# A change to a kernel

A Trainium2 kernel in raw Bass. Each change is traced through the code before it is run; then its result is given, and at the end why.

## The inputs

From the reference program:

~~~python
D_MODEL = 2048
BATCH = 1
SEQ = 512
DEPTH = 2
DEC_BATCH = 1
DEC_SEQ = 32
PAST_LEN = 512
CHUNK = 64
Q_BLOCK = 128
N_ATT_LAYERS = (DEPTH + 1) // 2
N_POOL_LAYERS = DEPTH // 2
H_A = 8
DQK = 64
DV_A = 2 * DQK
W_A = H_A * DV_A
H_B = 8
Q_LORA = 512
KV_LORA = 512
NOPE_DIM = 128
ROPE_DIM = 64
V_DIM = 128
W_B = H_B * V_DIM
ROPE_THETA = 10000.0
W_ATT = W_A + W_B
ATT_SPLITS = [W_A, 2 * W_A, 3 * W_A, 3 * W_A + Q_LORA, 3 * W_A + Q_LORA + KV_LORA,
              3 * W_A + Q_LORA + KV_LORA + ROPE_DIM]
IN_ATT = 3 * W_A + Q_LORA + KV_LORA + ROPE_DIM + W_ATT
POOL_WINDOWS = (2, 4, 8, 16)
N_POOL_GROUPS = 4
W_C = D_MODEL
POOL_GW = W_C // N_POOL_GROUPS
POOL_STATE = max(POOL_WINDOWS) - 1
EPS = 1e-6
SUBLN_EPS = 1e-5
NEG_INF = -1e30
DIFF_SCALE = DQK ** -0.5
MLA_SCALE = (NOPE_DIM + ROPE_DIM) ** -0.5
kernel_name = "chunk_causal_diffattn_mla_pool_stream_step"
~~~

The reference program's inputs, by name, type and shape:

~~~text
x_prompt: float32 [1, 512, 2048]
x_sample: float32 [1, 32, 2048]
c_prompt: float32 [1, 2048]
c_sample: float32 [1, 2048]
cache_diff_k: float32 [1, 1, 512, 8, 128]
cache_diff_v: float32 [1, 1, 512, 8, 128]
cache_mla_ckv: float32 [1, 1, 512, 512]
cache_mla_kpe: float32 [1, 1, 512, 64]
state_pool: float32 [1, 1, 15, 2048]
g_norm: float32 [2, 2048]
w_ada: float32 [2, 2048, 6144]
b_ada: float32 [2, 6144]
w_in_att: float32 [1, 2048, 6208]
w_out_att: float32 [1, 2048, 2048]
lam_q1: float32 [1, 64]
lam_k1: float32 [1, 64]
lam_q2: float32 [1, 64]
lam_k2: float32 [1, 64]
g_subln: float32 [1, 128]
g_qa: float32 [1, 512]
w_uq: float32 [1, 512, 8, 128]
w_uqr: float32 [1, 512, 8, 64]
w_uk: float32 [1, 512, 8, 128]
w_uv: float32 [1, 512, 8, 128]
g_kva: float32 [1, 512]
w_in_pool: float32 [1, 2048, 4096]
w_grp_pool: float32 [1, 4, 512, 512]
scale_pool: float32 [1, 2048]
w_out_pool: float32 [1, 2048, 2048]
g_final: float32 [2048]
~~~

## The kernel

This version passes the check below. Parts that the changes do not touch are left out, as marked.

~~~python
from contextlib import ExitStack
import math
import numpy as np
import concourse.bass as bass
from concourse import mybir
F32 = mybir.dt.float32
F32R = mybir.dt.float32r
ALU = mybir.AluOpType
ACT = mybir.ActivationFunctionType
AX = mybir.AxisListType
P = 128
D = 2048
KT = D // P
NP, NS = 512, 32
R = NP + NS
HALF = R // 2
PAST = 512
HEADS = 8
QT = NP // P
KTS = PAST // P + 1
SKEYS = PAST + NS
LORA = 512
LT = LORA // P
ZT = 32
ZQ, ZK, ZV = 8, 16, 24
GT = 16
ADA_PE = 20
# ... lines 28 to 33 left out
DIFF_SCALE = DQK ** -0.5
MLA_SCALE = (128 + 64) ** -0.5
# ... lines 36 to 39 left out
G_KPE = ADA_PE
# ... lines 41 to 44 left out
G_PIN = G_O2 + KT
G_GRP = G_PIN + 2 * KT
# ... lines 47 to 57 left out
        self.sem, self.base, self.k, self.t, self.per = sem, 0, 0, None, 0
# ... lines 59 to 67 left out
def program(nc, xT, cT, cB, w_ada_pe, w_ada_dve, bada, gnorm, w_kpe, w_z, w_gate, w_out, w_pin, w_grp, w_pout,
# ... lines 69 to 72 left out
    g_scr = nc.dram_tensor("gate_scratch", (GT, P, R), F32, kind="Internal").ap()
# ... lines 74 to 76 left out
    with keep:
        def sb(name, shape, dt=F32, scope=keep):
            return scope.enter_context(nc.sbuf_tensor(name, shape, dt))
        def sem(name):
            return keep.enter_context(nc.semaphore(name))
# ... lines 82 to 101 left out
        over_h = ExitStack()
        w_early = sb("w_early", [P, 2, D], scope=over_h)
        over_h.close()
        h_hi = sb("h_hi", [P, KT, R], F32R)
        h_lo = sb("h_lo", [P, KT, R], F32R)
        over_raw = ExitStack()
        kn_hi0 = sb("kn_hi0", [P, 2, NP], F32R, over_raw)
        kn_lo0 = sb("kn_lo0", [P, 2, NP], F32R, over_raw)
# ... lines 110 to 115 stand in the diff
        sb("half_raw1", [P, D // 2], scope=over_half)
        vr_lo = sb("vr_lo", [P, 2, QT, P], F32R, over_half)
        over_half.close()
        w_raw = sb("w_raw", [P, 2, D])
        kpe = sb("kpe", [P, R])
# ... lines 121 to 125 left out
        id_t = sb("id_t", [P, P])
# ... lines 127 to 144 left out
        PS = keep.enter_context(nc.psum_tensor("banks", [P, 8, 512], F32))
# ... lines 146 to 148 left out
        rows = lambda ap: ap.rearrange("p (a r) -> p a r", a=2)
# ... lines 150 to 161 left out
        cond_b = sb("cond_b", [P, 2, D], scope=ada_stack)
# ... lines 163 to 180 left out
        ckT = sb("ckT", [P, LT, R], scope=mla)
        qls = sb("qls", [P, LT, HEADS, NS], scope=mla)
        qps = sb("qps", [P, HEADS, NS], scope=mla)
# ... lines 184 to 212 left out
        early.close()
# ... lines 214 to 217 left out
        vb_his, vb_los = (vb_hi0, vb_hi1), (vb_lo0, vb_lo1)
        ml_samp = ExitStack()
# ... lines 220 to 236 stand in the diff
        ptd_lo = sb("ptd_lo", [P, 2, QT, NP], F32R, dif)
        vrs = sb("vrs", [NS, HEADS, P], scope=dif)
# ... lines 239 to 269 left out
        condb_in = sem("condb_in")
# ... lines 271 to 274 left out
        cond_ready = sem("cond_ready"); mod_ready = sem("mod_ready"); condb_ready = sem("condb_ready")
        adr_used = sem("adr_used")
        split_ready = sem("split_ready")
        mm_done = sem("mm_done")
# ... lines 279 to 281 left out
        xn_ready = sem("xn_ready"); hf_ready = sem("hf_ready"); h_ready = sem("h_ready")
# ... lines 283 to 285 left out
        lam_sum = sem("lam_sum")
# ... lines 287 to 293 stand in the diff
        wr_in = sem("wr_in"); wv_in = sem("wv_in"); wkT_in = sem("wkT_in"); sg_in = sem("sg_in")
        kp_hi = sem("kp_hi"); kp_lo = sem("kp_lo")
        ml_item = sem("ml_item"); ml_hi = sem("ml_hi"); ml_ev = sem("ml_ev")
        ml_qpe = sem("ml_qpe"); ml_qs_hi = sem("ml_qs_hi"); ml_qs = sem("ml_qs")
        ml_score = sem("ml_score"); ml_max = sem("ml_max"); ml_exp = sem("ml_exp"); ml_norm = sem("ml_norm")
        ml_tr = sem("ml_tr"); ml_pt_hi = sem("ml_pt_hi"); ml_pt = sem("ml_pt"); ml_pv = sem("ml_pv")
# ... lines 300 to 306 stand in the diff
        df_hi = sem("df_hi"); df_lo = sem("df_lo")
# ... lines 308 to 325 left out
        def vchain(dve, ins):
            dve.wait_ge(dve_step, dv.inc(ins))
        def pairs(ap):
            return ap.rearrange("(t s) p n -> s t p n", s=2)
        def tile_of(pair, s, t):
            return pair[s, bass.ds(t, 1)].rearrange("t p n -> p (t n)")
# ... lines 332 to 335 left out
        def lower_h0(eng, k):
            eng.wait_ge(hf_ready, k + 1)
            for c, r in GROUP_ROWS:
                ins = eng.scalar_tensor_tensor(out=h_lo[:, k, r], in0=x[:, k, r], scalar=mod[:, c, k:k + 1],
                                               in1=h_hi[:, k, r].bitcast(F32), op0=ALU.add, op1=ALU.subtract)
# ... lines 341 to 346 stand in the diff
        def item_bank(t, k):
# ... lines 348 to 384 left out
        wz2, wg2, wo2, wp2, wy2 = (pairs(a) for a in (w_z, w_gate, w_out, w_pin, w_pout))
# ... lines 386 to 389 left out
        def _(sp):
            sp.dma_start(cond_t[:], cT).then_inc(cond_in, 16)
            def load_w(src, slot, ready=None):
                if ready is not None:
                    sp.wait_ge(split_ready, ready)
                sp.dma_start(w_raw[:, slot], src).then_inc(raw_in[slot], 16)
# ... lines 396 to 439 left out
            def load_sg(t):
                sp.dma_start(sg[:], g_scr[HEADS + 2 * t:HEADS + 2 * t + 2].rearrange("h p r -> p h r")).then_inc(sg_in, 16)
            for t in range(HEADS // 2):
# ... lines 443 to 450 left out
                if t >= 3:
                    sp.wait_ge(ml_fin, 2 * (t - 2) + 1)
# ... lines 453 to 464 left out
                if t == 0:
                    sp.wait_ge(mm_done, G_OUT)
# ... lines 467 to 486 stand in the diff
                sp.dma_start(qd[:, s], z_out[ZQ + h, :, 0:NP]).then_inc(qk_in[s], 16)
# ... lines 488 to 498 left out
            def load_half(src, g):
                sp.wait_ge(split_ready, g - G_KPE)
                sp.dma_start(w_raw[:, g % 2, 0:D // 2], src).then_inc(raw_in[g % 2], 16)
            def load_x_half(n):
# ... lines 503 to 508 stand in the diff
            sp.wait_ge(latent_out, 32)
            for z0, dst in ((ZQ, qds), (ZK, kds)):
                sp.dma_start(dst[:], z_out[z0:z0 + HEADS, :, NP:R].rearrange("h p r -> p h r")).then_inc(new_in, 16)
# ... lines 512 to 536 left out
            sp.dma_start(cond_b[:], cB.to_broadcast((P, 2 * D)).rearrange("p (a d) -> p a d", a=2)).then_inc(condb_in, 16)
# ... lines 538 to 546 left out
            with sp.Fori(0, KT // 2 - 1) as t:
                for s in range(2):
                    sp.wait_ge(split_ready, 2 * t + 2 + G_O2 - G_KPE + s)
                    sp.dma_start(w_raw[:, (G_O2 + s) % 2, 0:D // 2],
                                 tile_of(wo2, s, t + 1)[:, 0:D // 2]).then_inc(raw_in[(G_O2 + s) % 2], 16)
            with sp.Fori(0, KT // 2) as t:
                for s in range(2):
                    load_w(tile_of(wp2, s, t), (G_PIN + s) % 2, 2 * t + G_PIN - G_KPE + s)
                for s in range(2):
                    sp.wait_ge(adr_used, 2 * t + (ADA_P0 + ADA_P1 + s))
                    sp.dma_start(w_adr[:, 1], tile_of(wd2, s, t + (ADA_P0 + ADA_P1) // 2)).then_inc(adr_in[s], 16)
            with sp.Fori(KT // 2, KT) as t:
                for s in range(2):
                    load_w(tile_of(wp2, s, t), (G_PIN + s) % 2, 2 * t + G_PIN - G_KPE + s)
            sp.wait_ge(adr_used, ADA_P0 + ADA_P1 + KT)
            for g in range(2):
                load_w(w_grp[g], (G_GRP + g) % 2, G_GRP - G_KPE + g)
            for g in range(4):
# ... lines 565 to 568 left out
                load_w(w_grp[g + 2] if g < 2 else w_pout[g - 2], (G_GRP + g) % 2, G_GRP + 2 - G_KPE + g)
# ... lines 570 to 584 left out
        def _(pool):
# ... lines 586 to 593 left out
            for a, lat in enumerate((cq, ckT)):
                for c in range(LT):
                    dst = lat_sum[:, a] if c == 0 else lat_sq[:]
# ... lines 597 to 619 left out
        def _(pe):
            def small(out, lhsT, rhs, start, stop):
                return pe.matmul(out, lhsT, rhs, start=start, stop=stop)
# ... lines 623 to 638 left out
            def tile_products(slot, k, first, last):
                ks = slice(k * P, (k + 1) * P)
                for i, (w, h) in enumerate(((w_hi, h_hi), (w_hi, h_lo), (w_lo, h_hi))):
                    for a in range(2):
                        m = small(PS[:, 2 * slot + a, 0:HALF], w[:, slot, ks], h[:, k, a * HALF:(a + 1) * HALF],
                                  first and i == 0, last and i == 2)
                return m
# ... lines 646 to 656 left out
            def first_tile(ks):
                if ks[0] == 0:
                    big_wait(G_KPE)
                for k in ks:
# ... lines 661 to 670 stand in the diff
                pe.wait_ge(split_ready, twice_t + (g - G_KPE + 2))
                pe.wait_ge(acc_free[g % 2], t + turn_of(g))
            def big_loop(g0, first, end):
                with pe.Fori(first, end) as t:
                    for s in range(2):
                        big_wait(g0 + s, 2 * t, t)
                        big_tile((g0 + s) % 2)
# ... lines 678 to 755 left out
            def scores(w):
# ... lines 757 to 766 left out
                dst = PS[:, w % 2, 0:n]
# ... lines 768 to 773 left out
            def turn(w):
# ... lines 775 to 778 left out
                if w >= 2:
                    pe.wait_ge(ml_pt, w - 1)
                for j in range(i + 1):
                    m = pe.transpose(PS[:, 4 + w % 2, j * P:(j + 1) * P], px[:, w % 3, j * P:(j + 1) * P], id_t[:])
                m.then_inc(ml_tr, 1)
            def weighted(dst, v_hi, v_lo, p_hi, p_lo):
                for j in range(QT):
                    for n, (v, p) in enumerate(((v_hi, p_hi), (v_lo, p_hi), (v_hi, p_lo))):
                        m = small(dst[:, P * j:NP], v(j), p[:, j, P * j:NP], j == 0 and n == 0, j == QT - 1 and n == 2)
                return m
            def values(h):
                t, s = divmod(h, 2)
                es = slice(s * P, (s + 1) * P)
                pe.wait_ge(ml_pt, 4 * h + 4)
                pe.wait_ge(ml_ev, ITEMS * t + I_V + 2)
                if h >= 2:
# ... lines 795 to 800 stand in the diff
                    pe.wait_ge(acc_free[0], turn_of(G_OUT + G_OUT % 2))
                    for a in range(2):
                        m = small(PS[:, a, 0:HALF], swap_t[:], kpe[:, a * HALF:(a + 1) * HALF], True, True)
                    m.then_inc(kp_swap, 1)
            for w in range(ML_UNITS + LAG + 1):
                if w < ML_UNITS:
                    scores(w)
                if LAG <= w < ML_UNITS + LAG:
                    turn(w - LAG)
                if w >= LAG + 4 and (w - LAG) % 4 == 0:
                    values((w - LAG) // 4 - 1)
# ... lines 812 to 857 stand in the diff
                m = pe.transpose(PS[0:NS, 2 + h // 4, (h % 4) * P:(h % 4 + 1) * P], vds[:, h, :], id_t[:])
# ... lines 859 to 897 left out
            def d_values_in(h):
                bank = job_bank("v", h)
# ... lines 900 to 904 left out
            def d_turn(w):
                h, i = d_unit(w)
                bank = job_bank("t", w)
# ... lines 908 to 924 left out
            def d_sample_values(t):
                pe.wait_ge(df_tev, tev_count("t", 9 * t + 8))
                pe.wait_ge(vc_in, 32 * t + 32)
                bank = job_bank("s", t)
                bank_wait("s", t)
                for s in range(2):
                    for j in range(KTS):
                        last = j == KTS - 1
# ... lines 933 to 998 left out
            m.then_inc(mm_done, 1)
            def diff_half(g, twice_t=0, t=0):
# ... lines 1001 to 1003 left out
                m.then_inc(mm_done, 1)
            pe.wait_ge(df_scaled, HEADS)
            diff_half(G_O2 + 1)
            with pe.Fori(1, KT // 2) as t:
                for s in range(2):
                    diff_half(G_O2 + s, 2 * t, t)
# ... lines 1010 to 1016 stand in the diff
                pe.wait_ge(split_ready, G_GRP + g - G_KPE + 2)
                d_hi, d_lo = d_halves[g]
                for n in range(4):
                    if g == 0 and n < 2:
                        pe.wait_ge(acc_free[n], turn_of(G_GRP + (G_GRP + n) % 2))
# ... lines 1022 to 1048 left out
        def _(act):
# ... lines 1050 to 1066 left out
            def affine1():
                with act.Fori(0, KT // 4) as t:
                    for s in range(4):
                        act.wait_ge(xn_ready, 4 * t + (KT + s + 1))
                        for c, r in GROUP_ROWS:
                            ins = act.activation(at(h_hi, 4 * t + s)[:, r], scaled_x[s][:, r], ACT.Identity,
                                                 bias=mod[:, c, bass.ds(4 * t + (3 * KT + s), 1)])
# ... lines 1074 to 1080 left out
            for c in range(CHUNKS):
# ... lines 1082 to 1084 left out
                for q in range(4):
                    m = PE_MOD[c] + q
                    ins = act.activation(mod[:, :, m], PS[:, 3, 2 * (4 * c + q):2 * (4 * c + q) + 2], ACT.Identity,
                                         bias=bada_t[:, m:m + 1])
# ... lines 1089 to 1107 left out
            def store_loop(g0, first, end, func, out2, base, ada=None):
                with act.Fori(first, end) as t:
                    for s in range(2):
                        if ada is not None:
                            load_ada(t, s, ada + s)
                        slot = (g0 + s) % 2
# ... lines 1114 to 1166 left out
            for w in range(ML_UNITS + LAG + 1):
                if w < ML_UNITS:
                    n = P * (unit(w % 8)[1] + 1)
                    if w >= 3:
                        act.wait_ge(ml_tr, w - 2)
                    act.wait_ge(ml_max, w + 1)
                    act.activation(px[:, w % 3, 0:n], PS[:, w % 2, 0:n], ACT.Exp, bias=st[:, 1, w:w + 1],
                                   scale=MLA_SCALE, accum_out=st[:, 2, w:w + 1]).then_inc(ml_exp, 1)
                if LAG <= w < ML_UNITS + LAG:
                    v = w - LAG
                    s, i = unit(v % 8)
                    act.wait_ge(ml_tr, v + 1)
                    act.activation(pt_hi[:, s, 0:i + 1, P * i:P * i + P],
                                   PS[:, 4 + v % 2, 0:P * (i + 1)].rearrange("p (j q) -> p j q", q=P),
                                   ACT.Copy).then_inc(ml_pt_hi, 1)
# ... lines 1182 to 1199 stand in the diff
                if h >= 2:
                    act.wait_ge(df_score, d_last(h - 2) + 1)
                act.activation(qd_hi[:, s], qd[:, s], ACT.Copy).then_inc(df_hi, 1)
                act.activation(kd_hi[:, s], kd[:, s], ACT.Copy).then_inc(df_hi, 1)
            def half_hi(g, t2=0, t=0):
                act.wait_ge(raw_in[g % 2], 16 * t + 16 * (g // 2 + 1 - ADA_PE // 2))
                act.wait_ge(mm_done, t2 + (g - 1))
                act.activation(half_slots(g)[0], w_raw[:, g % 2, 0:D // 2], ACT.Copy).then_inc(w_upper, 1)
# ... lines 1208 to 1210 left out
            def evict_half(n):
                g = G_OUT + n
                act.wait_ge(mm_done, g + 1)
                if n >= 2:
                    act.wait_ge(x1_added, n - 1)
                for bank, cols, r, c in parts(R):
                    ins = act.activation(y_half[n % 2][:, r], PS[:, 6 + bank, cols], ACT.Identity,
                                         scale=mod[:, c, 2 * KT + n:2 * KT + n + 1])
# ... lines 1219 to 1227 left out
            for w in range(D_UNITS + DLAG + 1):
                if w % 3 == 0 and w:
                    evict_half(w // 3 - 1)
                if w < D_UNITS:
                    h, i = d_unit(w)
                    act.wait_ge(df_max, w + 1)
                    if i is None:
                        if w >= 9:
                            act.wait_ge(df_tr, w - 8)
                        act.activation(rows(pxds[:]), PS[:, 2 * (w % 2):2 * (w % 2) + 2, 0:HALF], ACT.Exp, bias=std[:, w, 1:2],
                                       scale=DIFF_SCALE, accum_out=std[:, w, 2:3]).then_inc(df_exp, 1)
                    else:
# ... lines 1240 to 1242 left out
                        for e in range(2):
                            ins = act.activation(pxd[:, w % 3, e, 0:n], PS[:, 2 * (w % 2) + e, 0:n], ACT.Exp,
                                                 bias=std[:, w, 2 + e:3 + e], scale=DIFF_SCALE,
                                                 accum_out=std[:, w, 4 + e:5 + e])
# ... lines 1247 to 1252 left out
                if 1 <= w <= D_UNITS:
# ... lines 1254 to 1256 left out
                    if i is not None:
                        n = P * (i + 1)
                        act.activation(pxd[:, v % 3, 1, 0:n], pxd[:, v % 3, 1, 0:n], ACT.Copy,
                                       scale=std[:, v, 0:1]).then_inc(df_p2, 1)
# ... lines 1261 to 1310 left out
            def gated(t, g0, n, gate_tile, ada=None, halves=False):
                for s in range(2):
                    if ada is not None:
                        load_ada(t, s, ada + s)
                    slot = (g0 + s) % 2
                    act.wait_ge(mm_done, 2 * t + (g0 + s + 1))
                    act.wait_ge(sq_added, 2 * t + (KT * n + s - 1))
                    for bank, cols, r, c in parts(R):
                        ins = act.activation(stage[:, s, r], PS[:, 2 * slot + bank, cols], ACT.Identity,
                                             scale=mod[:, c, bass.ds(2 * t + (gate_tile + s), 1)])
                    ins.then_inc(acc_free[slot], 1)
                    if halves:
                        half_hi(g0 + s + 2, 2 * t, t)
                    act.wait_ge(x_new, 2 * t + (KT * (n - 1) + s + 1))
# ... lines 1325 to 1336 stand in the diff
                act.activation(u_ext[:, PAD + NP:2 * PAD + NP], at(pool_pre, t), ACT.Copy)
                act.wait_ge(mm_done, 2 * t + (G_PIN + 1))
                for bank, cols, r, c in parts(R):
                    off = PAD + r.start + PAD * c
                    ins = act.activation(u_ext[:, off:off + r.stop - r.start], PS[:, 2 * us + bank, cols], ACT.Copy)
# ... lines 1342 to 1344 left out
                act.wait_ge(mm_done, 2 * t + (G_PIN + 2))
                act.activation(rows(stage[:, 1]), acc[gs], ACT.Silu).then_inc(acc_free[gs], 1)
                act.wait_ge(acc_free[gs], t + turn_of(G_PIN + 3))
# ... lines 1348 to 1370 left out
        def _(dve):
# ... lines 1372 to 1383 left out
            def add_bias(a, b):
                for c in range(2):
                    ins = dve.tensor_tensor(mod[:, c, a:b], mod[:, c, a:b], bada_t[:, a:b], ALU.add)
                vchain(dve, ins)
            def fold_scale(n, k0=0, k1=KT):
                a = (3 * n + 1) * KT
                for c in range(2):
                    ins = dve.scalar_tensor_tensor(out=aff[:, c, k0:k1], in0=mod[:, c, a + k0:a + k1], scalar=1.0,
                                                   in1=gnorm_t[:, n, k0:k1], op0=ALU.add, op1=ALU.mult)
                vchain(dve, ins)
            def split(g, t2=0, t=0):
                slot = g % 2
                dve.wait_ge(raw_in[slot], 16 * t + 16 * (g // 2 + 1 - ADA_PE // 2))
                dve.wait_ge(mm_done, t2 + (g - 1))
                vchain(dve, dve.tensor_copy(w_hi[:, slot], w_raw[:, slot]))
                dve.tensor_tensor(w_lo[:, slot], w_raw[:, slot], w_hi[:, slot].bitcast(F32),
                                  ALU.subtract).then_inc(split_ready, 1)
            def make_h1():
                with dve.Fori(0, KT // 4) as t:
                    dve.wait_ge(h_ready, 4 * t + (KT + 2))
                    def scaled(s):
                        for c, r in GROUP_ROWS:
                            ins = dve.scalar_tensor_tensor(out=scaled_x[s][:, r], in0=at(x, 4 * t + s)[:, r],
# ... lines 1407 to 1409 left out
                    def lower(s):
                        dve.wait_ge(hf_ready, 4 * t + (KT + s + 1))
                        for c, r in GROUP_ROWS:
                            ins = dve.scalar_tensor_tensor(out=at(h_lo, 4 * t + s)[:, r], in0=scaled_x[s][:, r],
# ... lines 1414 to 1424 left out
            def ada_tile(a, t2, t, buf=None, to=None):
                slot = a % 2
# ... lines 1427 to 1450 left out
            def scaled0(ks):
                for k in ks:
                    for c, r in GROUP_ROWS:
                        ins = dve.scalar_tensor_tensor(out=x[:, k, r], in0=x[:, k, r], scalar=aff[:, c, k:k + 1],
# ... lines 1455 to 1507 left out
            for a, (lat, g_v) in enumerate(((cq, gqa_v), (ckT, gkva_v))):
                dve.wait_ge(mq_std, a + 1)
                vchain(dve, dve.reciprocal(lat_r[a][:], lat_r[a][:]))
                for c in range(LT):
                    ins = dve.scalar_tensor_tensor(out=lat[:, c, :], in0=lat[:, c, :], scalar=g_v[:, c:c + 1],
# ... lines 1513 to 1561 left out
            def finish(h):
# ... lines 1563 to 1569 left out
                dve.tensor_tensor(h_lo[:, HEADS + h, 0:NP], fo[:], h_hi[:, HEADS + h, 0:NP].bitcast(F32),
                                  ALU.subtract).then_inc(ml_fin, 1)
            for k in range(ITEMS):
                item_out(0, k)
                if k == I_Q + 1:
# ... lines 1575 to 1577 left out
                    vchain(dve, dve.tensor_tensor(kpe[:], kpe[:], qpr[:], ALU.add))
                    dve.memset(lam_in[:, 0, 0:1], 0.0).then_inc(kp_done, 1)
                if k == I_SWAP:
                    dve.wait_ge(kp_hi, 1)
                    dve.tensor_tensor(kpe_lo[:], kpe[:], kpe_hi[:].bitcast(F32), ALU.subtract).then_inc(kp_lo, 1)
            for w in range(ML_UNITS + LAG + 1):
                if w < ML_UNITS:
                    n = P * (unit(w % 8)[1] + 1)
# ... lines 1586 to 1591 stand in the diff
                    dve.wait_ge(ml_pt_hi, v + 1)
                    dve.tensor_tensor(pt_lo[:, s, 0:i + 1, P * i:P * i + P],
                                      PS[:, 4 + v % 2, 0:P * (i + 1)].rearrange("p (j q) -> p j q", q=P),
                                      pt_hi[:, s, 0:i + 1, P * i:P * i + P].bitcast(F32), ALU.subtract).then_inc(ml_pt, 1)
                if w < ML_UNITS:
                    dve.wait_ge(ml_exp, w + 1)
# ... lines 1598 to 1603 stand in the diff
                if w >= LAG + 4 and (w - LAG) % 4 == 0:
                    finish((w - LAG) // 4 - 1)
            dve.wait_ge(ml_fin, HEADS + 1)
# ... lines 1607 to 1626 stand in the diff
                dve.wait_ge(df_hi, 2 * h + 1)
                dve.tensor_tensor(qd_lo[:, s], qd[:, s], qd_hi[:, s].bitcast(F32), ALU.subtract).then_inc(df_lo, 1)
# ... lines 1629 to 1709 left out
            for h in range(HEADS):
                dve.wait_ge(df_sq, h + 1)
                ins = dve.scalar_tensor_tensor(out=od[:, h], in0=od[:, h], scalar=gsub_v, in1=sgd[:, h],
# ... lines 1713 to 1735 left out
            def update(g, t2, t, n, k, slot):
                dve.wait_ge(acc_free[g % 2], t + turn_of(g + 2))
                dve.tensor_tensor(at(x, t2 + k), at(x, t2 + k), stage[:, slot], ALU.add).then_inc(x_new, 1)
# ... lines 1739 to 1745 left out
            for k in range(KT - 4, KT):
                update(G_O2 + k, 0, 0, 1, k, k % 2)
                if k < KT - 2:
                    half_lo(G_O2 + k + 2)
                if k == KT - 2:
# ... lines 1751 to 1756 stand in the diff
            us = G_PIN % 2
            first, samp = slice(PAD, PAD + NP), slice(2 * PAD + NP, 2 * PAD + R)
            dve.wait_ge(condb_ready, 2)
            for grp, w in enumerate(WIN):
                with dve.Fori(4 * grp, 4 * grp + 4) as t:
# ... lines 1762 to 1768 stand in the diff
                    width = 2 * PAD + R
                    src = u_ext
                    for step, dst in zip(range(grp + 1), (w2, w4, w2, w4)):
                        lag = 1 << step
                        lo = 2 * lag - 1
                        vchain(dve, dve.tensor_tensor(dst[:, lo:width], src[:, lo:width], src[:, lo - lag:width - lag], ALU.add))
                        src = dst
                    dve.scalar_tensor_tensor(out=d_st[:, NP:R], in0=src[:, samp], scalar=1.0 / w, in1=u_ext[:, samp],
                                             op0=ALU.mult, op1=ALU.subtract)
                    dve.tensor_tensor(fix[:], src[:, PAD:PAD + 16], rcount_t[:, grp, :], ALU.mult)
                    vchain(dve, dve.scalar_tensor_tensor(out=d_st[:, 0:NP], in0=src[:, first], scalar=1.0 / w,
                                                         in1=u_ext[:, first], op0=ALU.mult, op1=ALU.subtract))
                    dve.tensor_tensor(d_st[:, 0:16], fix[:], u_ext[:, PAD:PAD + 16], ALU.subtract)
                    last = pool_last[:, bass.ds(t, 1), :, :].rearrange("p t a k -> p (t a) k")
# ... lines 1783 to 1789 stand in the diff
                dv.end(4)
# ... lines 1791 to 1797 left out
            def group_out(q):
                n = q % 4
                if q < KT:
# ... lines 1801 to 1804 left out
                    dve.scalar_tensor_tensor(out=rows(stage[:, q % 2]), in0=PS[:, 2 * n:2 * n + 2, 0:HALF],
                                             scalar=scale_v[:, q:q + 1], in1=rows(pg[:, n]),
                                             op0=ALU.mult, op1=ALU.mult).then_inc(grp_y, 1)
# ... lines 1808 to 1811 left out
            dve.wait_ge(mm_done, G_GRP)
# ... lines 1813 to 1824 stand in the diff
                dv.loop(t, 2)
                for s in range(2):
                    split(G_POUT + s + 1, 2 * t, t)
                    update(G_POUT + s, 2 * t, t, 2, s, s)
            dv.end(KT // 2 - 1)
            split(G_END - 1)
# ... lines 1831 to 1834 left out
            for k in range(KT):
                dve.scalar_tensor_tensor(out=x[:, k], in0=x[:, k], scalar=gfin_v[:, k:k + 1], in1=rstd[:],
                                         op0=ALU.mult, op1=ALU.mult).then_inc(y_fin, 1)
# ... lines 1838 to 1938 left out
~~~

## The check

Each version is built for the chip and then run in the instruction-level simulator with its race detector on. The run must end, and the outputs must be finite and agree with the reference within bounds. A version can fail by a data race, a semaphore race, a deadlock, NaN or inf, wrong values, a read of memory that it has not written, or a refusal by the build. The simulator fills memory that was never written with NaN and refuses most reads of bytes that still belong to an earlier tile.

## Change 1, to the kernel above

~~~diff
--- before.py
+++ after.py
@@ -110,6 +110,9 @@
         vb_hi0 = sb("vb_hi0", [P, QT, 2 * P], F32R, over_raw)
         vb_lo0 = sb("vb_lo0", [P, QT, 2 * P], F32R, over_raw)
         over_raw.close()
+        over_val = ExitStack()
+        wva = sb("wva", [P, LT, HEADS * P], scope=over_val)
+        over_val.close()
         over_half = ExitStack()
         sb("half_raw0", [P, D // 2], scope=over_half)
         vr_hi = sb("vr_hi", [P, 2, QT, P], F32R, over_half)
@@ -220,17 +223,16 @@
         sb("under_samp", [P, LT * R + (LT * HEADS + HEADS) * NS + 2 * R], scope=ml_samp)
         ccT = sb("ccT", [P, LT, PAST], scope=ml_samp)
         sb("after_ccT", [P, LT * R - LT * PAST], scope=ml_samp)
+        sb("under_units", [P, 20 * NP], scope=ml_samp)
+        ccR = sb("ccR", [P, LT, LORA], scope=ml_samp)
+        kpc = sb("kpc", [P, PAST], scope=ml_samp)
+        ckR = sb("ckR", [P, LORA], scope=ml_samp)
+        pxs = sb("pxs", [P, 2, SKEYS], scope=ml_samp)
         pts = sb("pts", [P, 2, KTS, P], scope=ml_samp)
+        ols = sb("ols", [P, LT, HEADS, NS], scope=ml_samp)
         sgs = sb("sgs", [P, HEADS, NS], scope=ml_samp)
         ofs = sb("ofs", [P, HEADS, NS], scope=ml_samp)
         sts = sb("sts", [P, 2, 4], scope=ml_samp)
-        sb("after_sts", [P, 4 * NP - 2 * KTS * P - 2 * HEADS * NS - 8 + 16 * NP], scope=ml_samp)
-        ccR = sb("ccR", [P, LT, LORA], scope=ml_samp)
-        kpc = sb("kpc", [P, PAST], scope=ml_samp)
-        wva = sb("wva", [P, LT, HEADS * P], scope=ml_samp)
-        ckR = sb("ckR", [P, LORA], scope=ml_samp)
-        pxs = sb("pxs", [P, 2, SKEYS], scope=ml_samp)
-        ols = sb("ols", [P, LT, HEADS, NS], scope=ml_samp)
         ml_samp.close()
         dif = ExitStack()
         pxd = sb("pxd", [P, 3, 2, NP], scope=dif)
@@ -287,7 +289,7 @@
         out_done = sem("out_done")
         dv = Tally(dve_step)
         mq_in = sem("mq_in"); lat_step = sem("lat_step"); mq_sum = sem("mq_sum"); mq_var = sem("mq_var")
-        mq_std = sem("mq_std"); mq_norm = sem("mq_norm"); mq_tr = sem("mq_tr"); mq_ev = sem("mq_ev")
+        mq_std = sem("mq_std"); mq_norm = sem("mq_norm");
         kp_swap = sem("kp_swap"); kp_done = sem("kp_done"); latent_out = sem("latent_out")
         wq_in = [sem(f"wq_in{s}") for s in range(2)]
         wk_in = [sem(f"wk_in{s}") for s in range(2)]
@@ -300,7 +302,7 @@
         ml_fo = sem("ml_fo"); ml_o_hi = sem("ml_o_hi"); ml_fin = sem("ml_fin")
         qps_zero = sem("qps_zero")
         ms_in = sem("ms_in"); ms_w_in = sem("ms_w_in");
-        ms_olev = sem("ms_olev"); ms_ob = sem("ms_ob"); ms_fin = sem("ms_fin")
+        ms_mm = sem("ms_mm"); ms_act = sem("ms_act"); ms_vec = sem("ms_vec"); ms_fin = sem("ms_fin")
         qk_in = [sem(f"qk_in{s}") for s in range(2)]
         vd_in = [sem(f"vd_in{s}") for s in range(2)]
         kc_in = sem("kc_in"); vc_in = sem("vc_in"); new_in = sem("new_in"); vds_in = sem("vds_in"); df_g_in = sem("df_g_in"); df_r_in = sem("df_r_in")
@@ -341,6 +343,9 @@
             ins.then_inc(h_ready, 1)
         GROUP_ROWS = ((0, slice(0, NP)), (1, slice(NP, R)))
         ML_UNITS = 8 * (HEADS // 2)
+        S_KEYS, S_SCORE, S_TURN, S_VALUE, S_OUT = 1, (2, 5), (3, 6), (4, 7), 8
+        S_KEYS_EV, S_EXP, S_VALUE_EV = 1, (2, 4), (3, 5)
+        S_MAX, S_NORM, S_TURN_EV = (1, 4), (2, 5), (3, 6)
         ITEMS = 9
         I_Q, I_ROPE, I_K, I_SWAP, I_V, I_QL = 0, 2, 3, 5, 6, 8
         items_at = {0: (0,), 1: (1,), 2: (2,), 3: (3,), 4: (4,), 5: (5,), 6: (6,), 7: (7, 8)}
@@ -467,20 +472,22 @@
                     for s in range(2):
                         sp.wait_ge(stored[s], 16 * (ZT + GT) // 2)
                     load_sg(0)
-            for t in range(2, HEADS // 2):
-                sp.wait_ge(ml_fin, 2 * t + 1)
-                load_sg(t)
+            sp.wait_ge(ml_fin, 5)
+            load_sg(2)
             sp.wait_ge(ml_item, ITEMS * (HEADS // 2))
-            sp.wait_ge(ml_score, ML_UNITS - 7)
             sp.dma_start(ccT[:], ckvT.rearrange("(c p) k -> p c k", p=P)).then_inc(ms_in, 16)
-            sp.dma_start(ccR[:], ckv.rearrange("(k p) c -> p k c", p=P)).then_inc(ms_in, 16)
+            sp.wait_ge(ml_score, ML_UNITS - 8)
             for e in range(2):
                 sp.dma_start(kpc[64 * e:64 * e + 64, :], kpeT).then_inc(ms_in, 16)
+            sp.dma_start(ccR[:], ckv.rearrange("(k p) c -> p k c", p=P)).then_inc(ms_in, 16)
+            sp.wait_ge(ml_pv, HEADS - 2)
             for h in range(HEADS):
                 sp.dma_start(wva[:, :, h * P:(h + 1) * P],
                              w_uv[h].rearrange("p (c v) -> p c v", c=LT)).then_inc(ms_w_in, 16)
+            sp.dma_start(sgs[:], g_scr[HEADS:2 * HEADS, :, NP:R].rearrange("h p r -> p h r")).then_inc(ms_w_in, 16)
+            sp.wait_ge(ml_fin, 7)
+            load_sg(3)
             sp.wait_ge(ml_fin, HEADS + 1)
-            sp.dma_start(sgs[:], g_scr[HEADS:2 * HEADS, :, NP:R].rearrange("h p r -> p h r")).then_inc(ms_w_in, 16)
             def load_head(h):
                 s = h % 2
                 sp.dma_start(vd[:, s], z_out[ZV + h, :, 0:NP]).then_inc(vd_in[s], 16)
@@ -503,6 +510,7 @@
                 if n >= 2:
                     sp.wait_ge(x1_out[n % 2], 16 * (n // 2))
                 sp.dma_start(x_half[n % 2][:], xT[:, n]).then_inc(x1_in[n % 2], 16)
+            sp.wait_ge(ms_mm, S_OUT)
             for n in range(2):
                 load_half(w_out[n][:, D // 2:D], G_OUT + n)
             sp.wait_ge(ms_fin, 1)
@@ -661,10 +669,8 @@
                     pe.wait_ge(h_ready, k + 3)
                     m = tile_products(G_KPE % 2, k, k == 0, k == KT - 1)
                 return m
-            def big_tile(slot, h_wait=None):
+            def big_tile(slot):
                 for k in range(KT):
-                    if h_wait is not None:
-                        pe.wait_ge(h_ready, h_wait + k + 3)
                     m = tile_products(slot, k, k == 0, k == KT - 1)
                 m.then_inc(mm_done, 1)
             def big_wait(g, twice_t=0, t=0):
@@ -795,6 +801,48 @@
                     pe.wait_ge(ml_fo, h - 1)
                 weighted(PS[:, 6 + s, :], lambda j: vb_his[t % 2][:, j, es], lambda j: vb_los[t % 2][:, j, es],
                          pt_hi[:, s], pt_lo[:, s]).then_inc(ml_pv, 1)
+            def samp_keys():
+                pe.wait_ge(ml_ev, ITEMS * (HEADS // 2))
+                for c in range(LT):
+                    m = pe.transpose(PS[0:NS, 3, c * P:(c + 1) * P], ckT[:, c, NP:R], id_t[:])
+                m.then_inc(ms_mm, 1)
+            def samp_scores(g):
+                if g == 0:
+                    pe.wait_ge(ms_in, 64)
+                pe.wait_ge(ms_act, S_VALUE_EV[0] if g else S_KEYS_EV)
+                heads = slice(4 * g, 4 * g + 4)
+                old, new = slice(0, PAST - HALF), slice(PAST - HALF, HALF)
+                for bank, cols, keys_c, keys_p in (
+                        (2, slice(0, HALF), lambda c: ccT[:, c, 0:HALF], kpc[:, 0:HALF]),
+                        (3, old, lambda c: ccT[:, c, HALF:PAST], kpc[:, HALF:PAST]),
+                        (3, new, lambda c: ckT[:, c, NP:R], kpe[:, NP:R])):
+                    for c in range(LT):
+                        small(PS[:, bank, cols], qls[:, c, heads, :].rearrange("p h r -> p (h r)"), keys_c(c), c == 0, False)
+                    m = small(PS[:, bank, cols], qps[:, heads, :].rearrange("p h r -> p (h r)"), keys_p, False, True)
+                m.then_inc(ms_mm, 1)
+            def samp_turn(g):
+                pe.wait_ge(ms_vec, S_NORM[g])
+                for j in range(KTS):
+                    nk = P if j < KTS - 1 else NS
+                    dst = PS[0:nk, 2, j * P:(j + 1) * P] if j < KTS - 1 else PS[0:nk, 3, 0:P]
+                    m = pe.transpose(dst, pxs[:, g, j * P:j * P + nk], id_t[:])
+                m.then_inc(ms_mm, 1)
+            def samp_values(g):
+                pe.wait_ge(ms_vec, S_TURN_EV[g])
+                for c in range(LT):
+                    cs = slice(c * P, (c + 1) * P)
+                    for j in range(KTS):
+                        last = j == KTS - 1
+                        m = small(PS[:, 2, cs], ckR[0:NS, cs] if last else ccR[:, j, cs],
+                                  pts[0:NS, g, j, :] if last else pts[:, g, j, :], j == 0, last)
+                m.then_inc(ms_mm, 1)
+            def samp_out():
+                pe.wait_ge(ms_act, S_VALUE_EV[1])
+                pe.wait_ge(ms_w_in, 16 * (HEADS + 1))
+                for h in range(HEADS):
+                    for c in range(LT):
+                        m = small(PS[:, 3, NS * h:NS * h + NS], wva[:, c, h * P:(h + 1) * P], ols[:, c, h, :], c == 0, c == LT - 1)
+                m.then_inc(ms_mm, 1)
             for k in range(ITEMS):
                 item(0, k)
                 if k == I_Q + 1:
@@ -812,46 +860,18 @@
                 if w < ML_UNITS - 8:
                     for k in items_at[w % 8]:
                         item(w // 8 + 1, k)
+                if w == ML_UNITS - 8:
+                    samp_keys()
+                for g, w0 in enumerate((ML_UNITS - 7, ML_UNITS - 4)):
+                    if w == w0:
+                        samp_scores(g)
+                    if w == w0 + 1:
+                        samp_turn(g)
+                    if w == w0 + 2:
+                        samp_values(g)
+                if w == ML_UNITS:
+                    samp_out()
             pe.wait_ge(ml_fin, HEADS + 1)
-            for c in range(LT):
-                m = pe.transpose(PS[0:NS, 4, c * P:(c + 1) * P], ckT[:, c, NP:R], id_t[:])
-            m.then_inc(mq_tr, 1)
-            pe.wait_ge(ms_in, 64)
-            SPLIT = HALF
-            for g in range(2):
-                heads = slice(4 * g, 4 * g + 4)
-                old, new = slice(0, PAST - SPLIT), slice(PAST - SPLIT, SPLIT)
-                for bank, cols, keys_c, keys_p in (
-                        (2 * g, slice(0, SPLIT), lambda c: ccT[:, c, 0:SPLIT], kpc[:, 0:SPLIT]),
-                        (2 * g + 1, old, lambda c: ccT[:, c, SPLIT:PAST], kpc[:, SPLIT:PAST]),
-                        (2 * g + 1, new, lambda c: ckT[:, c, NP:R], kpe[:, NP:R])):
-                    for c in range(LT):
-                        small(PS[:, bank, cols], qls[:, c, heads, :].rearrange("p h r -> p (h r)"), keys_c(c), c == 0, False)
-                    m = small(PS[:, bank, cols], qps[:, heads, :].rearrange("p h r -> p (h r)"), keys_p, False, True)
-                m.then_inc(ml_score, 1)
-            for g in range(2):
-                pe.wait_ge(ml_norm, ML_UNITS + g + 1)
-                pe.wait_ge(mq_ev, 1)
-                for j in range(KTS):
-                    nk = P if j < KTS - 1 else NS
-                    dst = PS[0:nk, 4 + g, j * P:(j + 1) * P] if j < KTS - 1 else PS[0:nk, 6 + g, 0:P]
-                    m = pe.transpose(dst, pxs[:, g, j * P:j * P + nk], id_t[:])
-                m.then_inc(ml_tr, 1)
-            for g in range(2):
-                pe.wait_ge(ml_pt, ML_UNITS + g + 1)
-                for c in range(LT):
-                    cs = slice(c * P, (c + 1) * P)
-                    for j in range(KTS):
-                        last = j == KTS - 1
-                        m = small(PS[:, g, cs], ckR[0:NS, cs] if last else ccR[:, j, cs],
-                                  pts[0:NS, g, j, :] if last else pts[:, g, j, :], j == 0, last)
-                m.then_inc(ml_pv, 1)
-            pe.wait_ge(ms_olev, 2)
-            pe.wait_ge(ms_w_in, 16 * (HEADS + 1))
-            for h in range(HEADS):
-                for c in range(LT):
-                    m = small(PS[:, 2, NS * h:NS * h + NS], wva[:, c, h * P:(h + 1) * P], ols[:, c, h, :], c == 0, c == LT - 1)
-            m.then_inc(ms_ob, 1)
             pe.wait_ge(ms_fin, 1)
             pe.wait_ge(vds_in, 16)
             for h in range(HEADS):
@@ -1010,7 +1030,12 @@
             row_sums(1)
             for s in range(2):
                 big_wait(G_PIN + s)
-                big_tile((G_PIN + s) % 2, KT)
+            for k in range(KT):
+                pe.wait_ge(h_ready, KT + k + 3)
+                for s in range(2):
+                    m = tile_products((G_PIN + s) % 2, k, k == 0, k == KT - 1)
+                    if k == KT - 1:
+                        m.then_inc(mm_done, 1)
             big_loop(G_PIN, 1, KT)
             for g in range(4):
                 slot = (G_GRP + g) % 2
@@ -1182,18 +1207,20 @@
                 if w < ML_UNITS - 8:
                     for k in items_at[w % 8]:
                         item_hi(w // 8 + 1, k)
+                if w == ML_UNITS - 8:
+                    act.wait_ge(ms_mm, S_KEYS)
+                    act.activation(ckR[0:NS, :], PS[0:NS, 3, :], ACT.Copy).then_inc(ms_act, 1)
+                for g, w0 in enumerate((ML_UNITS - 7, ML_UNITS - 4)):
+                    if w == w0 + 1:
+                        act.wait_ge(ms_vec, S_MAX[g])
+                        act.activation(rows(pxs[:, g]), PS[:, 2:4, 0:HALF], ACT.Exp, bias=sts[:, g, 1:2],
+                                       scale=MLA_SCALE, accum_out=sts[:, g, 2:3]).then_inc(ms_act, 1)
+                    if w == w0 + 3:
+                        act.wait_ge(ms_mm, S_VALUE[g])
+                        act.activation(ols[:, :, 4 * g:4 * g + 4, :].rearrange("p c h r -> p c (h r)"),
+                                       PS[:, 2, :].rearrange("p (c n) -> p c n", c=LT), ACT.Copy).then_inc(ms_act, 1)
                 if w >= LAG + 4 and (w - LAG) % 4 == 0:
                     out_hi((w - LAG) // 4 - 1)
-            act.wait_ge(mq_tr, 1)
-            act.activation(ckR[0:NS, :], PS[0:NS, 4, :], ACT.Copy).then_inc(mq_ev, 1)
-            for g in range(2):
-                act.wait_ge(ml_max, ML_UNITS + g + 1)
-                act.activation(rows(pxs[:, g]), PS[:, 2 * g:2 * g + 2, 0:HALF], ACT.Exp, bias=sts[:, g, 1:2],
-                               scale=MLA_SCALE, accum_out=sts[:, g, 2:3]).then_inc(ml_exp, 1)
-            for g in range(2):
-                act.wait_ge(ml_pv, HEADS + g + 1)
-                act.activation(ols[:, :, 4 * g:4 * g + 4, :].rearrange("p c h r -> p c (h r)"),
-                               PS[:, g, :].rearrange("p (c n) -> p c n", c=LT), ACT.Copy).then_inc(ms_olev, 1)
             def split_hi(h):
                 s = h % 2
                 act.wait_ge(qk_in[s], 32 * (h // 2 + 1))
@@ -1325,12 +1352,12 @@
                     square(2 * t + s, stage[:, s])
             with act.Fori(0, KT // 2 - 1) as t:
                 gated(t, G_O2, 1, 2 * KT, halves=True)
+            act.wait_ge(condb_in, 32)
+            act.activation(cond_b[:], cond_b[:], ACT.Silu).then_inc(condb_ready, 1)
             with act.Fori(KT // 2 - 1, KT // 2) as t:
                 gated(t, G_O2, 1, 2 * KT)
             root(1)
             affine1()
-            act.wait_ge(condb_in, 32)
-            act.activation(cond_b[:], cond_b[:], ACT.Silu).then_inc(condb_ready, 1)
             act.wait_ge(pad_zero, 1)
             def u_and_gate(t, last):
                 us, gs = G_PIN % 2, (G_PIN + 1) % 2
@@ -1586,6 +1613,15 @@
                     dve.wait_ge(ml_score, w + 1)
                     vchain(dve, dve.tensor_reduce(st[:, 0, w:w + 1], PS[:, w % 2, 0:n], AX.X, ALU.max))
                     dve.tensor_scalar(st[:, 1, w:w + 1], st[:, 0, w:w + 1], -MLA_SCALE, None, ALU.mult).then_inc(ml_max, 1)
+                for g, w0 in enumerate((ML_UNITS - 7, ML_UNITS - 4)):
+                    if w == w0 + 1:
+                        dve.wait_ge(ms_mm, S_SCORE[g])
+                        vchain(dve, dve.tensor_reduce(sts[:, g, 0:1], PS[:, 2:4, 0:HALF], AX.XY, ALU.max))
+                        dve.tensor_scalar(sts[:, g, 1:2], sts[:, g, 0:1], -MLA_SCALE, None, ALU.mult).then_inc(ms_vec, 1)
+                    if w == w0 + 2:
+                        dve.wait_ge(ms_mm, S_TURN[g])
+                        dve.tensor_copy(pts[:, g, 0:KTS - 1, :].rearrange("p j q -> p (j q)"), PS[:, 2, :])
+                        dve.tensor_copy(pts[0:NS, g, KTS - 1, :], PS[0:NS, 3, 0:P]).then_inc(ms_vec, 1)
                 if LAG <= w < ML_UNITS + LAG:
                     v = w - LAG
                     s, i = unit(v % 8)
@@ -1598,6 +1634,11 @@
                     vchain(dve, dve.reciprocal(st[:, 3, w:w + 1], st[:, 2, w:w + 1]))
                     dve.tensor_scalar(px[:, w % 3, 0:n], px[:, w % 3, 0:n], st[:, 3, w:w + 1], None,
                                       ALU.mult).then_inc(ml_norm, 1)
+                for g, w0 in enumerate((ML_UNITS - 7, ML_UNITS - 4)):
+                    if w == w0 + 1:
+                        dve.wait_ge(ms_act, S_EXP[g])
+                        vchain(dve, dve.reciprocal(sts[:, g, 3:4], sts[:, g, 2:3]))
+                        dve.tensor_scalar(pxs[:, g], pxs[:, g], sts[:, g, 3:4], None, ALU.mult).then_inc(ms_vec, 1)
                 if w < ML_UNITS - 8:
                     for k in items_at[w % 8]:
                         item_out(w // 8 + 1, k)
@@ -1607,20 +1648,9 @@
             def halves_of_h(src, hi, lo, done):
                 vchain(dve, dve.tensor_copy(hi, src))
                 dve.tensor_tensor(lo, src, hi.bitcast(F32), ALU.subtract).then_inc(done, 1)
-            for g in range(2):
-                dve.wait_ge(ml_score, ML_UNITS + g + 1)
-                vchain(dve, dve.tensor_reduce(sts[:, g, 0:1], PS[:, 2 * g:2 * g + 2, 0:HALF], AX.XY, ALU.max))
-                dve.tensor_scalar(sts[:, g, 1:2], sts[:, g, 0:1], -MLA_SCALE, None, ALU.mult).then_inc(ml_max, 1)
-            for g in range(2):
-                dve.wait_ge(ml_exp, ML_UNITS + g + 1)
-                vchain(dve, dve.reciprocal(sts[:, g, 3:4], sts[:, g, 2:3]))
-                dve.tensor_scalar(pxs[:, g], pxs[:, g], sts[:, g, 3:4], None, ALU.mult).then_inc(ml_norm, 1)
-            for g in range(2):
-                dve.wait_ge(ml_tr, ML_UNITS + g + 1)
-                dve.tensor_copy(pts[:, g, 0:KTS - 1, :].rearrange("p j q -> p (j q)"), PS[:, 4 + g, :])
-                dve.tensor_copy(pts[0:NS, g, KTS - 1, :], PS[0:NS, 6 + g, 0:P]).then_inc(ml_pt, 1)
-            dve.wait_ge(ms_ob, 1)
-            vchain(dve, dve.tensor_tensor(ofs[:], PS[:, 2, 0:HEADS * NS].rearrange("p (h r) -> p h r", r=NS), sgs[:], ALU.mult))
+            dve.wait_ge(ms_w_in, 16 * (HEADS + 1))
+            dve.wait_ge(ms_mm, S_OUT)
+            vchain(dve, dve.tensor_tensor(ofs[:], PS[:, 3, 0:HEADS * NS].rearrange("p (h r) -> p h r", r=NS), sgs[:], ALU.mult))
             halves_of_h(ofs[:], h_hi[:, HEADS:2 * HEADS, NP:R], h_lo[:, HEADS:2 * HEADS, NP:R], ms_fin)
             def split_lo(h):
                 s = h % 2
@@ -1751,6 +1781,7 @@
                     split(G_PIN)
             dve.memset(lam_in[:, 0, 0:1], 0.0).then_inc(pad_free, 1)
             fold_scale(1)
+            split(G_PIN + 1)
             row_var(1)
             row_scale(1)
             make_h1()
@@ -1762,7 +1793,7 @@
                     t0 = t - 4 * grp
                     dv.loop(t0, 2 + grp + 1 + 1 + 1 + (4 if grp < 2 else 0))
                     dve_t2 = 2 * t
-                    split(G_PIN + 1, dve_t2, t)
+                    split(G_PIN + 2, dve_t2, t)
                     if grp < 2:
                         ada_tile(ADA_P0 + ADA_P1, dve_t2, t, 1)
                     dve.wait_ge(acc_free[us], t + turn_of(G_PIN + 2))
@@ -1783,7 +1814,7 @@
                     dve.tensor_copy(last[:, 0, :], u_ext[:, NP:PAD + NP])
                     vchain(dve, dve.tensor_copy(last[:, 1, :], u_ext[:, PAD + R:2 * PAD + R]))
                     dve.memset(lam_in[:, 0, 0:1], 0.0).then_inc(d_ready, 1)
-                    split(G_PIN + 2, dve_t2, t)
+                    split(G_PIN + 3, dve_t2, t)
                     if grp < 2:
                         ada_tile(ADA_P0 + ADA_P1 + 1, dve_t2, t, 1)
                     dve.wait_ge(d_stored, 16 * t + 16)
@@ -1813,12 +1844,13 @@
             lower_d(0)
             dve.wait_ge(pg_stored, 16 * KT)
             for g in range(4):
-                split(G_GRP + g + 1)
                 group_out(4 * g)
                 if g < 3:
                     lower_d(g + 1)
                 for n in range(1, 4):
                     group_out(4 * g + n)
+                if g < 3:
+                    split(G_GRP + g + 2)
                 dve.memset(lam_in[:, 0, 0:1], 0.0).then_inc(acc_free[(G_GRP + g) % 2], 1)
             group_out(KT)
             with dve.Fori(0, KT // 2 - 1) as t:
~~~

### Trace

1. The hunks in order:
- (a) `wva` moves into a new scope `over_val`, opened where `over_raw` closed.
- (b) `ml_samp` is laid out again: `under_units`, `ccR`, `kpc`, `ckR`, `pxs`, `pts`, `ols`, `sgs`, `ofs`, `sts`.
- (c) Semaphores `mq_tr`, `mq_ev`, `ms_olev`, `ms_ob` go; `ms_mm`, `ms_act`, `ms_vec` come, with `S_*` constants.
- (d) The sync queue reorders the `load_sg`, `ccT`, `kpc`, `ccR`, `wva` and `sgs` loads, and `load_half` waits on `ms_mm`.
- (e) `big_tile` loses `h_wait`.
- (f) The tensor, scalar and vector engines run the sample MLA inside the unit loop, in PSUM banks 2 and 3.
- (g) The first two PIN tiles are interleaved over k.
- (h) The `cond_b` Silu comes earlier.
- (i) The vector engine runs PIN splits one tile further ahead, and the group splits shift to match.

2. Space for `wva`. It takes 4*8*128 = 4096 words per partition. `w_raw` is 2*2048 = 4096 words at the same base, and so are `kn_hi0`, `kn_lo0`, `vb_hi0`, `vb_lo0` (1024 each). Is a parity-0 buffer still read when `wva` lands? Heads 4 and 5 (t=2) are the last parity-0 readers. `sp.wait_ge(ml_pv, HEADS - 2)` needs 6, which is `values(5)` complete. The scores of t=2 come earlier on the tensor engine, whose matmuls complete in program order. The later writers of `w_raw`, the `load_half` calls, wait `ms_mm` 8, after `samp_out` has read `wva`. Those bytes are ordered.

3. Space for `ml_samp`. The old padding after `after_ccT` was 1280+256+256+8 plus (2048-1280-512-8+8192), or 10240 words. `under_units` is 20*512 = 10240, so `ccR` keeps its start. The span after it was 9280 words and is now 2048+512+512+1088+1280+1024+256+256+8 = 6984. Offsets up to 6656 were already written by loads during the units. The end of `sgs`, `ofs` and `sts` lie beyond that, and the tensors beneath them are in lines left out. No finding can rest there.

4. Semaphore values of the sample pass, by hand.
- `ms_mm`: keys at w=24 gives 1; scores 0 at 25 gives 2; turn 0 at 26 gives 3; values 0 at 27 gives 4; scores 1 at 28 gives 5; turn at 29 gives 6; values at 30 gives 7; out at 32 gives 8.
- `ms_act`: `ckR` copy at w=24 gives 1; exp at 26 gives 2; `ols` at 28 gives 3; exp at 29 gives 4; `ols` at 31 gives 5.
- `ms_vec`: max and norm at w=26 give 1 and 2; `pts` at 27 gives 3; at 29 it reaches 4 and 5; at 30, 6.
All match the constants. `ms_in` receives 16+32+16 = 64, and `ms_w_in` receives 8*16+16 = 144, equal to `16 * (HEADS + 1)`.

5. Could these waits lock? `samp_turn(0)` at w=26 needs `ms_vec` 2. The vector engine's w=26 work needs unit 26's score and the turn of that trip, both issued before `samp_turn`. `samp_scores(1)` needs `ms_act` 3, whose input `ms_mm` 4 came at w=27. The sync queue's `ml_fin` 5 and 7 come from heads 3 and 5; head 3 finishes ahead of the sample pass, and every load the sample pass needs is issued before the wait for 7. No cycle.

6. Banks 2 and 3. `samp_keys` waits `ml_ev` 36, after the last item eviction. Scores wait the bank 3 copy. Turns wait the norm, which follows both the max read and the exp read. Values wait the `pts` copies. `samp_scores(1)` waits the bank 2 read by `ols`, and bank 3's read was already waited for in `samp_values(0)`. `samp_out` waits `ms_act` 5. Every reuse has a full wait, so no bank collision shows in the printed lines.

7. First PIN pair on the tensor engine. `big_wait(G_PIN + s)` for both s needs tile G_PIN+1 already split before the k loop. The new `split(G_PIN + 1)` before `row_var(1)` supplies it: it waits `mm_done` G_PIN, which is tile G_PIN-1 finished. Its raw load is the second `load_w` of the sync loop at t=0, issued before any `adr_used` wait of that loop. This closes.

8. The pool loop on the vector engine. At t=0 its order is now:
- `split(G_PIN + 2, dve_t2, t)`
- `ada_tile(ADA_P0 + ADA_P1, dve_t2, t, 1)`, as grp=0
- pooling, then `split(G_PIN + 3, ...)`, then `ada_tile(ADA_P0 + ADA_P1 + 1, ...)`.
The split begins `dve.wait_ge(raw_in[slot], 16 * t + 16 * (g // 2 + 1 - ADA_PE // 2))`. With g = G_PIN+2 this is 16 more than `split(G_PIN)` needed, so it needs the raw load of tile G_PIN+2. Who issues that, and when?

9. The sync loop, with A = `ADA_P0 + ADA_P1`:
- t=0: `load_w` of G_PIN, `load_w` of G_PIN+1.
- Then s=0: `sp.wait_ge(adr_used, A)`, load into `w_adr[:, 1]`.
- Then s=1: `sp.wait_ge(adr_used, A + 1)`, load into the same `w_adr[:, 1]`.
- t=1: `load_w` of G_PIN+2.
So the raw load of G_PIN+2 sits behind `adr_used` reaching A+1.

10. Can `adr_used` reach A+1 without the first `ada_tile` of this loop? The increment inside `ada_tile` is in lines left out. The printed waits fix the count: both loads of a pair go to one buffer, and the wait grows by one per tile. Eight trips with two tiles each give 16 = KT, and `sp.wait_ge(adr_used, ADA_P0 + ADA_P1 + KT)` follows. The total is one per tile, with none spare. Hence A+1 means ADA tile A is consumed, and that is the vector engine's `ada_tile(ADA_P0 + ADA_P1, ...)` at t=0.

11. The cycle: the vector engine is stopped in `split(G_PIN + 2)` on `raw_in`; that load is behind the sync queue's wait for `adr_used` A+1; that count comes only from `ada_tile`, which is behind the stopped split. Both queues take their waits in program order. Before the change the top split was G_PIN+1, loaded ahead of the `adr_used` waits, and G_PIN+2 was split only after `ada_tile`, so the chain was open. The early `split(G_PIN + 1)` does not help, because it asks for no later load. The other engines cannot release it either, since `raw_in` and `adr_used` have no other printed source.

12. Remaining places. The group splits cover G_GRP and G_GRP+1 at trip 15, then G_GRP+2 to G_GRP+4 = G_POUT for g=0 to 2, which joins `split(G_POUT + s + 1)`. The vchain count per trip stays 2 per split pair, as `dv.loop` states. The `cond_b` Silu waits `condb_in` 32, and its load precedes the PIN loads. None of these changes the finding.

13. Ranking. The sample pass shows no printed fault; the hidden tensors under `sts` and `sgs` leave a small chance of an earlier race. The wait cycle at the first pool trip is certain on every schedule, so the run is expected to stop there.

Verdict before the run: it deadlocks (chance of passing: 3 in 100).

### Result

The version deadlocked.

~~~text
DeadlockException: Deadlock detected!
simulate(): machine quiescent with 6 timeline(s) still parked — deadlock:
  Core 0: DVE waits for SP, SP waits for DVE.
  The program has branches, so an instruction said to be still to come may never run.
  Core 0: DVE is stuck at I-9857 (FusedRegOps, just before kernel.py:1425): raw_in1 (Sem106) is 656 and must be >= 672. SP I-431 (DMACopy, kernel.py:400) adds 16 on each pass of its loop, and SP is stuck in that loop at I-9772; 5 more instructions would add to it.
  Core 0: SP is stuck at I-9772 (FusedRegOps, just before kernel.py:565): adr_used (Sem121) is 60 and must be >= 61. DVE I-9933 (ISA, kernel.py:1461) would add 1, but comes 9 instructions after I-9857, where DVE is stuck; 3 more instructions would add to it.
  Core 0: PE is stuck at I-4695 (RegisterAlu, just before kernel.py:630): split_ready (Sem122) is 84 and must be >= 85. DVE I-9141 (TensorTensor, kernel.py:1426) would add 1, but comes 3 instructions after I-9857, where DVE is stuck; 13 more instructions would add to it.
  Core 0: PL is stuck at I-732 (TensorTensor, kernel.py:617): sq_ready (Sem126) is 32 and must be >= 33. ACT I-7223 (Activation, kernel.py:1080) would add 1, but comes 66 instructions after I-9817, where ACT is stuck; 1 more instruction would add to it.
  Core 0: ACT is stuck at I-9817 (FusedRegOps, just before kernel.py:1371): d_ready (Sem232) is 0 and must be >= 1. DVE I-9194 (Memset, kernel.py:1816) would add 1, but comes 27 instructions after I-9857, where DVE is stuck; 3 more instructions would add to it.
~~~

## Trying a fix

Step 11 found this cycle: `raw_in1` at 656 of 672 is the load behind `split(G_PIN + 2)`, and `adr_used` at 60 of 61 is A+1. With the sync queue as it is, the first `ada_tile` must precede that split; PE, PL and ACT only wait behind DVE.

~~~diff
--- before.py
+++ after.py
@@ -1794,7 +1794,7 @@
                     dv.loop(t0, 2 + grp + 1 + 1 + 1 + (4 if grp < 2 else 0))
                     dve_t2 = 2 * t
-                    split(G_PIN + 2, dve_t2, t)
                     if grp < 2:
                         ada_tile(ADA_P0 + ADA_P1, dve_t2, t, 1)
+                    split(G_PIN + 2, dve_t2, t)
                     dve.wait_ge(acc_free[us], t + turn_of(G_PIN + 2))
                     width = 2 * PAD + R
~~~

The first `ada_tile` needs only its own load, so `adr_used` reaches 61 and SP goes on to load G_PIN+2 and G_PIN+3, both ahead of its next `adr_used` wait. Each later trip repeats that order, and the chained-step total per trip is unchanged. The remaining risk is a fault in the later group splits or in left-out lines that the deadlock hid; the printed waits there close. Chance of passing: 82 in 100.

The patched version passed the check.

The run confirms that splitting `G_PIN + 2` behind the first ADA tile opens the cycle; the patched version was not run on a chip. It cures the fault and keeps every split one tile ahead, but gives up starting that split before the ADA tile. "Each later trip repeats that order" holds only while `grp < 2`; that `ada_tile` "needs only its own load" rests partly on left-out lines.

## Why change 1 failed

Each queue meets its waits in program order, as the code shows and the message bears out. Before the change, the pool loop's top split used a tile that the sync queue loaded ahead of the same trip's ADA waits, and that protected these lines. The Trainium skill's page on debugging hangs lists unsatisfiable semaphore waits as a cause of hangs, so a chip would hang too (not run).

The trace in hindsight. The verdict was right, by the real cause. Steps 8 to 11 decided it. Step 10 inferred one increment per tile from the printed waits, since the increment itself is in left-out lines; the message's counts bear it out. Step 11 ends with a loose phrase, "`raw_in` and `adr_used` have no other printed source": `load_half` and other `load_w` calls also increment `raw_in`, and no increment of `adr_used` is printed at all. As a statement about other engines it holds, since all printed increments of `raw_in` are on the sync queue. The sample pass in steps 2 to 6 recounts correctly (10240, 9280 and 6984 words; 8, 5 and 6 increments). The patched version keeps that pass unaltered and passes, so it does not lock, and the chance of an earlier race that step 13 left open is settled for the simulator. Step 5 never placed the unprinted `LAG`.

To carry over. When a consumer is moved one tile further ahead, find the load of that new tile in the producer's queue and check that no wait before it needs work the consumer does after the moved step.
